# A change to a kernel

A Trainium2 kernel in Tile. Each change is traced through the code before it is run; then its result is given, and at the end why.

## The inputs

From the reference program:

~~~python
D_MODEL = 1024
BATCH = 1
SEQ = 512
DEPTH = 2
HEAD_DIM = 64
N_HEADS_A = D_MODEL // HEAD_DIM
WIDTH_A = N_HEADS_A * HEAD_DIM
N_Q_HEADS_B = D_MODEL // HEAD_DIM
N_KV_HEADS_B = 4
GROUP_B = N_Q_HEADS_B // N_KV_HEADS_B
WIDTH_B = N_Q_HEADS_B * HEAD_DIM
KV_WIDTH_B = N_KV_HEADS_B * HEAD_DIM
WINDOW = 128
Q_BLOCK = 128
ROT_DIM = HEAD_DIM // 4
ROPE_THETA = 500000.0
EPS = 1e-6
N_A_LAYERS = DEPTH // 2
N_B_LAYERS = DEPTH - N_A_LAYERS
DEPTH_2 = 1
D_MIX = D_MODEL
HG_HEADS = 4
HG_DK = 128
HG_DV = 128
HG_WIDTH = HG_HEADS * HG_DV
HG_CHUNK = 64
SA_HEADS = 4
SA_HEAD_DIM = 64
SA_WIDTH = SA_HEADS * SA_HEAD_DIM
IDX_HEADS = 8
IDX_DIM = 32
IDX_TOPK_MAX = 256
IDX_TOPK_DIV = 4
CV_WIDTH = D_MIX - HG_WIDTH - SA_WIDTH
CV_WIDTH_FILTER = 31
D_FF = 4 * D_MODEL
N_MOD = 6
NEG_BIG = -1e30
TINY = 1e-30
D_IN = sum(IN_SIZES)
_drawn_inputs = setup_inputs
def setup_inputs(seed=0):
    out = dict(first_inputs(seed))
    for name, value in second_inputs(seed + 1).items():
        if name != "x":
            out[name + "_2"] = value
    return out
def setup_inputs(seed=0):
    import zlib
    import numpy as np
    out = dict(_drawn_inputs(seed))
    spreads = {}
    factors = {'norm_a_g': 7.429,
     'b_forget': 4.405,
     'qnorm_a_g': 8.0,
     'knorm_a_g': 8.0,
     'kv_norm_g': 8.0,
     'knorm_b_g': 8.0,
     'norm_b_g': 8.0,
     'qnorm_b_g': 8.0,
     'sinks': 64.0,
     'norm_mix_w_2': 31.368,
     'hg_onorm_w_2': 64.0,
     'cv_b_2': 200.0,
     'cv_ln_w_2': 200.0,
     'cv_ln_b_2': 200.0,
     'ada_b_2': 7.212,
     'norm_mlp_w_2': 8.0,
     'cv_w_2': 12.502,
     'mlp_w1_2': 7.846,
     'mlp_w2_2': 7.245}
    for name, (base, spread) in spreads.items():
        noise = np.random.default_rng([zlib.crc32(name.encode()), seed]).standard_normal(out[name].shape)
        drawn = base * np.exp(spread * noise) if base else spread * noise
        out[name] = __import__('jax').numpy.asarray(drawn.astype(out[name].dtype))
    for name, factor in factors.items():
        out[name] = (out[name] * factor).astype(out[name].dtype)
    return out
~~~

## The kernel

This version passes the check below. Parts that the changes do not touch are left out, as marked.

~~~python
from contextlib import ExitStack
import numpy as np
import concourse.bass as bass
import concourse.tile as tile
from concourse import mybir
from concourse._compat import with_exitstack
F32 = mybir.dt.float32
F32R = mybir.dt.float32r
BF16 = mybir.dt.bfloat16
U8 = mybir.dt.uint8
I32 = mybir.dt.int32
AF = mybir.ActivationFunctionType
ALU = mybir.AluOpType
AX = mybir.AxisListType
PSUM = bass.MemoryType.PSUM
DRAM = bass.MemoryType.DRAM
EPS = 1e-6
BIG = 1e30
NEG_BIG = -1e30
TINY = 1e-30
MAGIC = 12582912.0
COLS = {}
# ... lines 23 to 27 left out
NCOLS = _n
ROWS = {}
# ... lines 30 to 34 left out
NROWS = _n
CONST = {}
_n = 0
for _name, _w in (("ident", 128), ("causal", 128), ("band", 256), ("lev", 896)):
    CONST[_name] = (_n, _w)
    _n += _w
NCONST = _n
def _two_pi_parts():
    rest, parts = 2 * np.pi, []
    for _ in range(4):
        e = np.floor(np.log2(rest))
        c = np.floor(rest / 2.0 ** (e - 11)) * 2.0 ** (e - 11)
        parts.append(float(c))
        rest -= c
    return parts
@with_exitstack
def decoder_kernel(ctx: ExitStack, tc: tile.TileContext, a: dict, out: bass.AP, upto="all"):
    nc = tc.nc
    te, ve, ac, gp, sy = nc.tensor, nc.vector, nc.scalar, nc.gpsimd, nc.sync
    const = ctx.enter_context(tc.tile_pool(name="const", bufs=1))
    s8 = ctx.enter_context(tc.tile_pool(name="s8", bufs=10))
    wpool = ctx.enter_context(tc.tile_pool(name="wpool", bufs=1))
    work = ctx.enter_context(tc.tile_pool(name="work", bufs=1))
    small = ctx.enter_context(tc.tile_pool(name="small", bufs=1))
    psum = ctx.enter_context(tc.tile_pool(name="psum", bufs=1, space=PSUM))
    dram = ctx.enter_context(tc.tile_pool(name="dram", bufs=1, space=DRAM))
    def S8(shape, dt, name):
        return s8.tile(shape, dt, name=name, tag="s8")
    def W2(name, shape=(128, 512), dt=F32, tag="w2"):
        return work.tile(list(shape), dt, name=name, tag=tag, bufs={"w2": 8, "pt": 3}[tag])
    def S4(shape, name, dt=F32):
        return work.tile(list(shape), dt, name=name, tag="s4", bufs=7)
    def U4(name):
        return S4([128, 1024], name)
    def after(i, dep):
        tc.add_manual_dep(i.ins, dep.ins.name, mybir.DependencyInfo(mybir.DependencyClass.NoSync,
                          mybir.DependencyReason.DATA), reason="not before it is needed")
    def R4(name):
        return work.tile([128, 1024], F32, name=name, tag="r4", bufs=3)
    def SM(w, name):
        return small.tile([128, w], F32, name=name, tag=f"sm{w}", bufs=12 if w <= 8 else 6)
    def PM(name, shape=(128, 512), tag="mm"):
        return psum.tile(list(shape), F32, name=name, tag=tag, bufs={"mm": 3, "ss": 2, "tt": 2, "oo": 1}[tag])
    def ts(eng, o, i, s1, op0, s2=None, op1=None, **kw):
        if op1 is None:
            eng.tensor_scalar(o, i, s1, None, op0=op0, **kw)
        else:
            eng.tensor_scalar(o, i, s1, s2, op0=op0, op1=op1, **kw)
    def tt(eng, o, x, y, op):
        eng.tensor_tensor(o, x, y, op=op)
    def stt(o, x, s, y, op0, op1, **kw):
        ve.scalar_tensor_tensor(o, x, s, y, op0=op0, op1=op1, **kw)
    cst = const.tile([128, 512], F32, name="cst")
    sy.dma_start(cst, a["const"][:, 0:512])
    cols = const.tile([128, NCOLS], F32, name="cols")
    sy.dma_start(cols, a["cols"])
    for _c in ("qga", "qgb"):
        _o = COLS[_c][0]
        ve.tensor_scalar(cols[:, _o:_o + 1], cols[:, _o:_o + 1], -0.125, None, op0=ALU.mult)
    ident = cst[:, 0:128]
    causal = cst[:, 128:256]
    band = cst[:, 256:512]
    def col(name, j=0, n=1):
        o = COLS[name][0]
        return cols[:, o + j:o + j + n]
    def row_dma(dst, name, j=0, n=None):
        o, w = ROWS[name]
        n = w if n is None else n
        src = a["rows"][0:1, o + j:o + j + n]
        sy.dma_start(dst, src.to_broadcast([128, n]))
    rsm = const.tile([128, 88], F32, name="rsm")
    row_dma(rsm[:, 0:16], "sink")
    row_dma(rsm[:, 16:80], "ropeg")
    row_dma(rsm[:, 80:88], "freq")
    pos_i = const.tile([128, 4], I32, name="pos_i")
    sy.dma_start(pos_i, a["pos"])
    identb = const.tile([128, 128], BF16, name="identb")
    ve.tensor_copy(identb, ident)
    causb = const.tile([128, 128], BF16, name="causb")
    ve.tensor_copy(causb, causal)
    mhalf = const.tile([128, 16], F32, name="mhalf")
    gp.memset(mhalf, -0.5)
    ones1 = const.tile([128, 1], F32, name="ones1")
    gp.memset(ones1, 1.0)
    reset = const.tile([128, 512], F32, name="reset")
    gp.memset(reset, 1.0)
    gp.memset(reset.rearrange("p (c t) -> p c t", t=64)[:, :, 0:1], 0.0)
    def rstd(ss, w, n, name):
        m = SM(w, name + "m")
        ts(ve, m, ss, 1.0 / n, ALU.mult, EPS, ALU.add)
        r = SM(w, name + "r")
        tt(gp, r, m, mhalf[:, 0:w], ALU.pow)
        return r
    ropes = {}
    def rope_tables():
        pf = SM(4, "pf")
        ve.tensor_copy(pf, pos_i)
        ang = SM(32, "ang")
        tt(ve, ang.rearrange("p (t j) -> p t j", j=8), pf[:, :, None].to_broadcast([128, 4, 8]),
           rsm[:, None, 80:88].to_broadcast([128, 4, 8]), ALU.mult)
        n = SM(32, "n")
        ts(ve, n, ang, 1.0 / (2 * np.pi), ALU.mult, MAGIC, ALU.add)
        ts(ve, n, n, MAGIC, ALU.subtract)
        nh = SM(32, "nh")
        ts(ve, nh, n, 1.0 / 2048, ALU.mult, MAGIC, ALU.add)
        ts(ve, nh, nh, MAGIC, ALU.subtract, 2048.0, ALU.mult)
        nl = SM(32, "nl")
        tt(ve, nl, n, nh, ALU.subtract)
        r = ang
        for c in _two_pi_parts():
            for part in (nh, nl):
                r2 = SM(32, "rr")
                stt(r2, part, -c, r, ALU.mult, ALU.add)
                r = r2
        lim = 3.1415925
        rs = SM(32, "rs")
        ts(ve, rs, r, lim, ALU.min, -lim, ALU.max)
        rc = SM(32, "rc")
        ts(ve, rc, r, float(np.pi / 2), ALU.add)
        m = SM(32, "mm_")
        ts(ve, m, rc, float(np.pi), ALU.is_gt)
        rc2 = SM(32, "rc2")
        stt(rc2, m, float(-2 * np.pi), rc, ALU.mult, ALU.add)
        rc3 = SM(32, "rc3")
        ts(ve, rc3, rc2, lim, ALU.min, -lim, ALU.max)
        sn = SM(32, "sn")
        ac.activation(sn, rs, AF.Sin)
        cs = SM(32, "cs")
        ac.activation(cs, rc3, AF.Sin)
        sn3 = sn.rearrange("p (t j) -> p t j", j=8)
        cs3 = cs.rearrange("p (t j) -> p t j", j=8)
        for w, nm in ((0, "q"), (1, "k")):
            g1 = rsm[:, None, 16 + 32 * w:24 + 32 * w].to_broadcast([128, 4, 8])
            g2 = rsm[:, None, 24 + 32 * w:32 + 32 * w].to_broadcast([128, 4, 8])
            tab = const.tile([128, 4, 2, 2, 8], F32, name="rope" + nm)
            tt(ve, tab[:, :, 0, 0], cs3, g1, ALU.mult)
            tt(ve, tab[:, :, 0, 1], sn3, g1, ALU.mult)
            tt(ve, tab[:, :, 1, 1], cs3, g2, ALU.mult)
            stt(tab[:, :, 1, 0], sn3, -1.0, g2, ALU.mult, ALU.mult)
            ropes[nm] = tab
    rope_tables()
    def load_group(src, c=512, g=None, lo=ve):
        res = []
        for half in range(2):
            for q in range(2):
                r = wpool.tile([128, 2, c], F32, name="raw", tag="raw", bufs=2)
                sy.dma_start(r, src[:, 4 * half + 2 * q:4 * half + 2 * q + 2, :])
                wh = wpool.tile([128, 2, c], F32R, name="wh", tag="wh", bufs=5)
                wl = wpool.tile([128, 2, c], F32R, name="wl", tag="wl", bufs=5)
                if g is None:
                    ac.activation(wh, r, AF.Copy)
                    tt(lo, wl, r, wh.bitcast(F32), ALU.subtract)
                else:
                    for k in range(2):
                        kk = 4 * half + 2 * q + k
                        ac.activation(wh[:, k], r[:, k], AF.Identity, scale=g[:, kk:kk + 1])
                        stt(wl[:, k], r[:, k], g[:, kk:kk + 1], wh[:, k].bitcast(F32), ALU.mult, ALU.subtract)
                res.append((wh, wl))
        return res
    def mm3(o, pairs):
        n = len(pairs)
        for i, ((lh, ll), (rh, rl)) in enumerate(pairs):
            te.matmul(o, lh, rh, start=i == 0, stop=False)
            te.matmul(o, lh, rl, start=False, stop=False)
            te.matmul(o, ll, rh, start=False, stop=i == n - 1)
    def gemm_t(xt, w, tb, o):
        xh, xl = xt
        mm3(o, [((xh[k // 4][:, k % 4, tb * 128:tb * 128 + 128], xl[k // 4][:, k % 4, tb * 128:tb * 128 + 128]),
                 (w[k // 2][0][:, k % 2], w[k // 2][1][:, k % 2])) for k in range(8)])
    def gemm_w(xt, w, c0, m, o):
        xh, xl = xt
        mm3(o, [((w[k // 2][0][:, k % 2, c0:c0 + m], w[k // 2][1][:, k % 2, c0:c0 + m]),
                 (xh[k // 4][:, k % 4], xl[k // 4][:, k % 4])) for k in range(8)])
    def new_xt(name):
        return ([S8([128, 4, 512], F32R, name + f"h{i}") for i in range(2)],
                [S8([128, 4, 512], F32R, name + f"l{i}") for i in range(2)])
    def split_ps(xh, xl, ps):
        ac.activation(xh, ps, AF.Copy)
        tt(ve, xl, ps, xh.bitcast(F32), ALU.subtract)
    def to_xt(xt, u, tb):
        for q in range(2):
            pt = PM("pt", (128, 4, 128), "tt")
            for k in range(4):
                te.transpose(pt[:, k], u[:, (4 * q + k) * 128:(4 * q + k + 1) * 128], ident)
            split_ps(xt[0][q][:, :, tb * 128:tb * 128 + 128], xt[1][q][:, :, tb * 128:tb * 128 + 128], pt)
    def norm_r(h, u, name):
        ss = SM(1, name + "s")
        ac.activation(u, h, AF.Square, accum_out=ss)
        return rstd(ss, 1, 1024, name)
    mod = const.tile([128, 48], F32, name="mod")
    ada = {"j": 0}
    def ada_step(n=1):
        if ada["j"] == 0:
            crow = U4("crow")
            row_dma(crow, "c")
            cact = R4("cact")
            ac.activation(cact, crow, AF.Tanh, scale=0.5)
            stt(cact, cact, 1.0, crow, ALU.add, ALU.mult)
            ts(ve, cact, cact, 0.5, ALU.mult)
            ada["c"] = cact
        for j in range(ada["j"], min(48, ada["j"] + n)):
            w = R4("adaw")
            sy.dma_start(w, a["ada"][j])
            ve.tensor_tensor_reduce(w, w, ada["c"], 1.0, 0.0, op0=ALU.mult, op1=ALU.add, accum_out=mod[:, j:j + 1])
            ada["j"] = j + 1
    hd = {}
    for nm in ("a", "b", "c"):
        hd[nm] = dram.tile([128, 4, 1024], F32, name="hd" + nm)
    cd = dram.tile([16, 512], F32, name="cd")
    nag = R4("nag")
    row_dma(nag, "nag")
    xta = new_xt("xa")
    for tb in range(4):
        xx = U4("xx")
        sy.dma_start(xx, a["x"][tb])
        u = U4("u")
        r = norm_r(xx, u, "na")
        stt(u, xx, r, nag, ALU.mult, ALU.mult)
        to_xt(xta, u, tb)
    wf = load_group(a["wf"], 16)
    pf_ = PM("pf_")
    gemm_w(xta, wf, 0, 16, pf_[0:16])
    z = W2("z")
    ac.activation(z[0:16], pf_[0:16], AF.Identity, bias=col("bf")[0:16])
    ab = W2("ab")
    ac.activation(ab[0:16], z[0:16], AF.Abs)
    uu = W2("uu")
    ac.activation(uu[0:16], ab[0:16], AF.Exp, scale=-1.0)
    dd = W2("dd")
    ts(ve, dd[0:16], uu[0:16], 2.0, ALU.add)
    ve.reciprocal(dd[0:16], dd[0:16])
    sA = W2("sA")
    tt(ve, sA[0:16], uu[0:16], dd[0:16], ALU.mult)
    sq_ = W2("sq_")
    tt(ve, sq_[0:16], sA[0:16], sA[0:16], ALU.mult)
    pq = W2("pq")
    ts(ve, pq[0:16], sq_[0:16], 1.0 / 17, ALU.mult)
    for c in (15, 13, 11, 9, 7, 5, 3):
        stt(pq[0:16], pq[0:16], 1.0 / c, sq_[0:16], ALU.add, ALU.mult)
    stt(pq[0:16], pq[0:16], 1.0, sA[0:16], ALU.add, ALU.mult)
    ts(ve, pq[0:16], pq[0:16], 2.0, ALU.mult)
    stt(z[0:16], z[0:16], 0.0, pq[0:16], ALU.min, ALU.subtract)
    cc = W2("cc")
    ve.tensor_tensor_scan(cc[0:16], ones1[0:16].to_broadcast([16, 512]), z[0:16], 0.0, op0=ALU.mult, op1=ALU.add)
    ac.dma_start(cd, cc[0:16])
    def headnorm(ps, nh, name):
        sq = W2("sq")
        ac.activation(sq[:, :nh * 64], ps, AF.Square)
        ss = SM(8, name + "s")
        ve.tensor_reduce(ss[:, :nh], sq[:, :nh * 64].rearrange("p (h d) -> p h d", d=64), axis=AX.X, op=ALU.add)
        m = SM(8, name + "m")
        ts(ve, m[:, :nh], ss[:, :nh], 1.0 / 64, ALU.mult, EPS, ALU.add)
        r = SM(8, name + "r")
        tt(gp, r[:, :nh], m[:, :nh], mhalf[:, :nh], ALU.pow)
        qn = W2("qn")
        tt(ve, qn[:, :nh * 64].rearrange("p (h d) -> p h d", d=64), ps.rearrange("p (h d) -> p h d", d=64),
           r[:, :nh, None].to_broadcast([128, nh, 64]), ALU.mult)
        return qn
    def qk_group(xt, w, gcol, dst):
        for tb in range(4):
            ps = PM("psq")
            gemm_t(xt, w, tb, ps)
            qn = headnorm(ps, 8, "hn")
            ada_step()
            pt = PM("pt", (128, 4, 128), "tt")
            for p in range(4):
                te.transpose(pt[:, p], qn[:, p * 128:(p + 1) * 128], ident)
            ac.activation(dst[:, :, tb * 128:(tb + 1) * 128], pt, AF.Identity, scale=gcol)
    def v_group(xt, w, dst, c=512):
        for tb in range(4):
            ps = PM("psv")
            gemm_t(xt, w, tb, ps[:, :c])
            ac.activation(dst[:, tb], ps[:, :c], AF.Copy)
            ada_step()
    def prob(S, pos_row, n, init, nm, l, name):
        Sp = W2("Sp")
        ve.tensor_tensor_reduce(Sp[:, :n], S, pos_row, 1.0, init, op0=ALU.add, op1=ALU.min, accum_out=nm)
        P = W2("P")
        ac.activation(P[:, :n], Sp[:, :n], AF.Exp, bias=nm, scale=-1.0, accum_out=l)
        return P
    def normalise(P, l):
        rl = SM(1, "rl")
        ve.reciprocal(rl, l)
        gp.tensor_scalar(P, P, rl, 1.0, op0=ALU.mult, op1=ALU.mult)
    cnt = [0]
    def evac(o, i):
        cnt[0] += 1
        if cnt[0] % 2:
            ac.activation(o, i, AF.Copy)
        else:
            ve.tensor_copy(o, i)
    def fox_pair(qT, kT, v, p, pos_of, O):
        for i in range(4):
            n = 128 * (i + 1)
            PT = []
            for s in range(2):
                S = PM("S", tag="ss")
                pos_row, tri = pos_of(s, i)
                te.matmul(S[:, :n], qT[64 * s:64 * s + 64, p, i * 128:i * 128 + 128],
                          kT[64 * s:64 * s + 64, p, 0:n], start=True, stop=not tri)
                if tri:
                    te.matmul(S[:, n - 128:n], identb, causb, start=False, stop=True)
                nm, l = SM(1, "nm"), SM(1, "l")
                P = prob(S[:, :n], pos_row, n, 3e38, nm, l, "fx")
                normalise(P[:, :n], l)
                pt = PM("ptp", (128, 4, 128), "tt")
                for j in range(i + 1):
                    te.transpose(pt[:, j], P[:, j * 128:(j + 1) * 128], ident)
                T = W2("PT", (128, 4, 128), tag="pt")
                evac(T[:, :i + 1], pt[:, :i + 1])
                PT.append(T)
            for j in range(i + 1):
                for s in range(2):
                    te.matmul(O[64 * s:64 * s + 64, i * 128:(i + 1) * 128],
                              v[:, j, (2 * p + s) * 64:(2 * p + s + 1) * 64], PT[s][:, j],
                              start=j == 0, stop=j == i)
    def gate_unit(xt, w, c0):
        ps = PM("psg")
        gemm_w(xt, w, c0, 128, ps)
        t = W2("tg")
        ac.activation(t, ps, AF.Tanh, scale=0.5)
        y = W2("yg")
        return y, ve.scalar_tensor_tensor(y, t, 1.0, ps, op0=ALU.add, op1=ALU.mult)
    def finish_og(xt, k, o_ap, y):
        og = W2("og")
        stt(og, o_ap, 0.5, y, ALU.mult, ALU.mult)
        xh, xl = xt[0][k // 4][:, k % 4], xt[1][k // 4][:, k % 4]
        gp.tensor_scalar(xh, og, 1.0, 0.0, op0=ALU.mult, op1=ALU.add)
        tt(ve, xl, og, xh.bitcast(F32), ALU.subtract)
    xto = ([None, None], [None, None])
    osb = {}
    def gates(xt, wsrc, half, og, o_of, g=None):
        wg = load_group(wsrc, g=g)
        og[0][half] = S8([128, 4, 512], F32R, "ogh")
        og[1][half] = S8([128, 4, 512], F32R, "ogl")
        for m in range(4):
            y, last = gate_unit(xt, wg, 128 * m)
            ada_step()
            finish_og(og, 4 * half + m, o_of(m), y)
        return last
    for half in range(2):
        wq = load_group(a["wa"][3 * half])
        qT = S8([128, 4, 512], F32, "qT")
        qk_group(xta, wq, col("qga"), qT)
        wk = load_group(a["wa"][3 * half + 1])
        kT = S8([128, 4, 512], F32, "kT")
        qk_group(xta, wk, col("kga"), kT)
        wv = load_group(a["wa"][3 * half + 2])
        v = S8([128, 4, 512], F32, "v")
        v_group(xta, wv, v)
        for p in range(4):
            ck = S4([128, 2, 512], "ck")
            for s in range(2):
                h = 8 * half + 2 * p + s
                ac.dma_start(ck[:, s], cd[h:h + 1, :].to_broadcast([128, 512]))
            O = PM("O", tag="oo")
            fox_pair(qT, kT, v, p, lambda s, i: (ck[:, s, :128 * (i + 1)], True), O)
            if p % 2 == 0:
                osb[half, p // 2] = S4([128, 2, 512], "osb")
            ac.activation(osb[half, p // 2][:, p % 2], O, AF.Copy)
    for half in range(2):
        lastg = gates(xta, a["wa"][6 + half], half, xto, lambda m: osb[half, m // 2][:, m % 2])
    def residual(xt, wname, src, dst, late, gcast=None, then=None):
        hs = [S8([128, 2, 1024], F32, "hres") for _ in range(2)]
        for i in range(2):
            for j in range(2):
                after(sy.dma_start(hs[i][:, j], src(2 * i + j)), late)
        for cg in range(2):
            w = load_group(a[wname][cg])
            for tb in range(4):
                ps = PM("pso")
                gemm_t(xt, w, tb, ps)
                hv = hs[tb // 2][:, tb % 2, cg * 512:(cg + 1) * 512]
                if gcast is None:
                    tt(ve, hv, ps, hv, ALU.add)
                else:
                    t = W2("gm")
                    tt(ve, t, ps, gcast[:, cg * 512:(cg + 1) * 512], ALU.mult)
                    tt(gp, hv, t, hv, ALU.add)
                if cg == 1:
                    if dst is not None:
                        ac.dma_start(dst[:, tb], hs[tb // 2][:, tb % 2])
                    then(tb, hs[tb // 2][:, tb % 2])
    xtb = new_xt("xb")
    def after_a(tb, h):
        if upto == "A":
            sy.dma_start(out[tb], h)
            return
        u = U4("ub")
        r = norm_r(h, u, "nb")
        ts(ve, u, h, r, ALU.mult)
        to_xt(xtb, u, tb)
    residual(xto, "woa", lambda tb: a["x"][tb], hd["a"], lastg, then=after_a)
    if upto == "A":
        return
    def rope(qn, nh, tab):
        q4 = qn[:, :nh * 64].rearrange("p (h d) -> p h d", d=64)
        U = W2("ropeu", (128, 8, 2, 8))
        V = W2("ropev", (128, 8, 2, 8))
        for x0, t, o in ((0, 0, U), (8, 1, V)):
            tt(gp, o[:, :nh], q4[:, :, None, x0:x0 + 8].to_broadcast([128, nh, 2, 8]),
               tab[:, None, t].to_broadcast([128, nh, 2, 8]), ALU.mult)
        tt(gp, q4[:, :, 0:16], U[:, :nh].rearrange("p h a b -> p h (a b)"),
           V[:, :nh].rearrange("p h a b -> p h (a b)"), ALU.add)
    kvT = S8([128, 2, 2, 512], F32, "kvT")
    kTb = kvT[:, 0]
    vb = kvT[:, 1].rearrange("p m (t c) -> p (m t) c", c=256)
    wkv = load_group(a["wkv"], g=col("kvg", 0, 8))
    for tb in range(4):
        ps = PM("pskv")
        gemm_t(xtb, wkv, tb, ps)
        kn = headnorm(ps[:, 0:256], 4, "hk")
        ac.activation(vb[:, tb], ps[:, 256:512], AF.Copy)
        rope(kn, 4, ropes["k"][:, tb])
        pt = PM("pt", (128, 4, 128), "tt")
        for m in range(2):
            te.transpose(pt[:, m], kn[:, m * 128:(m + 1) * 128], ident)
        ac.activation(kTb[:, :, tb * 128:(tb + 1) * 128], pt[:, :2], AF.Identity, scale=col("kgb"))
    nsink = const.tile([128, 16], F32, name="nsink")
    ts(ve, nsink, rsm[:, 0:16], -1.0, ALU.mult)
    nbg = col("nbg", 0, 8)
    xto = ([None, None], [None, None])
    OT = {}
    for m in range(2):
        wq = load_group(a["wb"][m], g=nbg)
        qT = S8([128, 4, 512], F32, "qTb")
        for tb in range(4):
            ps = PM("psq")
            gemm_t(xtb, wq, tb, ps)
            qn = headnorm(ps, 8, "hn")
            rope(qn, 8, ropes["q"][:, tb])
            pt = PM("pt", (128, 4, 128), "tt")
            for p in range(4):
                te.transpose(pt[:, p], qn[:, p * 128:(p + 1) * 128], ident)
            ac.activation(qT[:, :, tb * 128:(tb + 1) * 128], pt, AF.Identity, scale=col("qgb"))
        for i in range(2):
            OT[m, i] = S4([128, 2, 512], "OT")
        for n in range(4):
            k0, nk = (0, 128) if n == 0 else ((n - 1) * 128, 256)
            nm, l = SM(8, "nm8"), SM(8, "l8")
            Ps = [S4([128, 4, 256], "Pb") for _ in range(2)]
            for s in range(2):
                for i2 in range(2):
                    S = PM("S", (128, 2, 256), tag="ss")
                    for ii in range(2):
                        i = 2 * i2 + ii
                        te.matmul(S[:, ii, :nk], qT[64 * s:64 * s + 64, i, n * 128:n * 128 + 128],
                                  kTb[64 * s:64 * s + 64, m, k0:k0 + nk], start=True, stop=True)
                    for ii in range(2):
                        i = 2 * i2 + ii
                        j = s * 4 + i
                        Sp = W2("Spb")
                        ve.tensor_tensor_reduce(Sp[:, :nk], S[:, ii, :nk], band[:, 256 - nk:256], 1.0,
                                                nsink[:, m * 8 + j:m * 8 + j + 1], op0=ALU.add, op1=ALU.min,
                                                accum_out=nm[:, j:j + 1])
                        ac.activation(Ps[s][:, i, :nk], Sp[:, :nk], AF.Exp, bias=nm[:, j:j + 1], scale=-1.0,
                                      accum_out=l[:, j:j + 1])
            e = SM(8, "e8")
            tt(ve, e, nm, rsm[:, m * 8:m * 8 + 8], ALU.add)
            ac.activation(e, e, AF.Exp)
            rl = SM(8, "rl8")
            tt(ve, rl, l, e, ALU.add)
            ve.reciprocal(rl, rl)
            O = PM("Ob", (128, 4, 128), tag="oo")
            nkb = nk // 128
            PTs = {}
            for s in range(2):
# ... lines 502 to 504 left out
                for kb in range(nkb):
                    pt = PM("ptp", (128, 4, 128), "tt")
                    for i in range(4):
                        te.transpose(pt[:, i], Ps[s][:, i, kb * 128:kb * 128 + 128], ident)
                    T = W2("PT", (128, 4, 128), tag="pt")
                    evac(T, pt)
                    PTs[s, kb] = T
            for kb in range(nkb):
                for s in range(2):
                    g = 2 * m + s
                    te.matmul(O[64 * s:64 * s + 64], vb[:, n - nkb + 1 + kb, g * 64:g * 64 + 64],
                              PTs[s, kb], start=kb == 0, stop=kb == nkb - 1)
            for i in range(2):
                evac(OT[m, i][:, :, n * 128:(n + 1) * 128], O[:, 2 * i:2 * i + 2])
    for m in range(2):
        lastg = gates(xtb, a["wb"][2 + m], m, xto, lambda i: OT[m, i // 2][:, i % 2], g=nbg)
    ada_step(48)
    tt(ve, mod, mod, col("adab", 0, 48), ALU.add)
    def mod_row(part, name, w=None):
        r = R4(name)
        if w is not None:
            row_dma(r, w)
        for q in range(2):
# ... lines 528 to 540 left out
    def after_b(tb, h):
        if upto == "B":
            sy.dma_start(out[tb], h)
            return
        u = U4("uc")
        r = norm_r(h, u, "nc")
        stt(u, h, r, A1, ALU.mult, ALU.mult)
        tt(gp, u, u, sh1, ALU.add)
        to_xt(xtc, u, tb)
# ... lines 550 to 552 left out
    levm = const.tile([128, 7, 128], U8, name="levm")
# ... lines 554 to 559 left out
        ps = PM("psi")
# ... lines 561 to 564 left out
    for tb in range(4):
        ps = PM("psv2")
# ... lines 567 to 571 left out
    def score(tb):
# ... lines 573 to 575 left out
        for h in range(8):
            S = PM("Si", tag="ss")
# ... lines 578 to 607 left out
    for tb in (1, 2, 3):
# ... lines 609 to 612 left out
        ps = PM("psqk")
# ... lines 614 to 616 left out
    glu = S4([128, 2, 542], "glu")
# ... lines 618 to 620 left out
        ps = PM("psc")
# ... lines 622 to 635 left out
    lb = const.tile([128, 4], F32, name="lb")
    tt(ve, lb, lbt, lbt, ALU.subtract)
    oml = const.tile([128, 4], F32, name="oml")
    ts(ve, oml, lb, -1.0, ALU.mult, 1.0, ALU.add)
    onr = const.tile([128, 512], F32, name="onr")
# ... lines 641 to 643 left out
    def hg_project(hh):
# ... lines 645 to 648 left out
        for j in range(2):
# ... lines 650 to 652 left out
            E = W2("E")
# ... lines 654 to 676 left out
        for tb in range(4):
# ... lines 678 to 685 left out
    def hg_head(h, kG, qv, gv, gg):
# ... lines 687 to 703 left out
        AT = W2("AT", (128, 4, 128), tag="pt")
        OFF = S4([128, 6, 128], "OFF")
        ps = PM("psA", (128, 4, 128), "ss")
# ... lines 707 to 709 left out
        for lev in range(9):
# ... lines 711 to 713 left out
            X = W2("X")
            if lev < 6:
                ref = vw(G)[:, :, 0, b - 1:b].to_broadcast([128, npair, b])
                tt(ve, vw(X)[:, :, 1], vw(G)[:, :, 1], ref, ALU.subtract)
                tt(ve, vw(X)[:, :, 0], ref, vw(G)[:, :, 0], ALU.subtract)
            else:
                nb = b // 64
                v5 = lambda t: t.rearrange("p (n s c t) -> p n s c t", s=2, c=nb, t=64)
                ofv = of[:, (lev - 6) * 8:(lev - 6) * 8 + 8].rearrange("p (n s c) -> p n s c", s=2, c=nb)
                for n_ in range(npair):
                    tt(ve, v5(X)[:, n_, 1], v5(G)[:, n_, 1],
                       ofv[:, n_, 1, :, None].to_broadcast([128, nb, 64]), ALU.add)
                    tt(ve, v5(X)[:, n_, 0], ofv[:, n_, 0, :, None].to_broadcast([128, nb, 64]),
                       v5(G)[:, n_, 0], ALU.subtract)
            ac.activation(X, X, AF.Exp)
            tt(ve, vw(X)[:, :, 1], vw(q)[:, :, 1], vw(X)[:, :, 1], ALU.mult)
            tt(gp, vw(X)[:, :, 0], vw(k)[:, :, 0], vw(X)[:, :, 0], ALU.mult)
            ps = PM("psA", (128, 4, 128), "ss")
            if lev < 7:
                for c in range(4):
                    x = X[:, c * 128:(c + 1) * 128]
                    te.matmul(ps[:, c], x, x, start=True, stop=True)
                ve.copy_predicated(AT, levm[:, lev:lev + 1].to_broadcast([128, 4, 128]), ps)
            elif lev == 7:
                for c in range(2):
                    te.matmul(ps[:, c], X[:, 256 * c:256 * c + 128], X[:, 256 * c + 128:256 * c + 256],
                              start=True, stop=True)
                ac.activation(OFF[:, 0:2], ps[:, 0:2], AF.Copy)
            else:
                for c in range(2):
                    te.matmul(ps[:, 2 * c:2 * c + 2], X[:, 128 * c:128 * c + 128], X[:, 256:512],
                              start=True, stop=True)
                ac.activation(OFF[:, 2:6], ps, AF.Copy)
        off = {(0, 1): 0, (2, 3): 1, (0, 2): 2, (0, 3): 3, (1, 2): 4, (1, 3): 5}
        O = PM("Oh", (128, 4, 128), tag="oo")
        for i in range(4):
            for j in range(i + 1):
                te.matmul(O[:, i], AT[:, i] if i == j else OFF[:, off[j, i]], gv[:, j, jj * 128:(jj + 1) * 128],
                          start=j == 0, stop=j == i)
        sq = W2("sq")
# ... lines 754 to 757 left out
        on = W2("on", (128, 4, 128))
        tt(ve, on, O, r[:, :, None].to_broadcast([128, 4, 128]), ALU.mult)
        tt(gp, on, on, gg[:, :, jj * 128:(jj + 1) * 128], ALU.mult)
        pt = PM("pth", (128, 4, 128), "tt")
        for tb in range(4):
            te.transpose(pt[:, tb], on[:, tb], ident)
        evac(mixa[:, h], pt.rearrange("p a b -> p (a b)"))
    hg0 = hg_project(0)
    for p in range(2):
        O = PM("Od", tag="oo")
        fox_pair(sqk[:, 0:2], sqk[:, 2:4], svw, p,
                 lambda s, i: (causal, False) if i == 0 else (pos_m[i], False), O)
        evac(mixb[:, p], O)
    cv = S4([128, 2, 512], "cv")
    for m in range(2):
        w0 = COLS["cvw"][0] + 31 * m
        if m == 0:
            ts(ve, cv[:, m], glu[:, m, 0:512], cols[:, w0:w0 + 1], ALU.mult)
        else:
            ac.activation(cv[:, m], glu[:, m, 0:512], AF.Copy, scale=cols[:, w0:w0 + 1])
        for j in range(1, 31):
            g, wj = glu[:, m, j:j + 512], cols[:, w0 + j:w0 + j + 1]
            if m == 0:
                stt(cv[:, m], g, wj, cv[:, m], ALU.mult, ALU.add)
            else:
                t = W2("tap")
                ac.activation(t, g, AF.Copy, scale=wj)
                tt(gp, cv[:, m], cv[:, m], t, ALU.add)
        ac.activation(cv[:, m], cv[:, m], AF.Identity, bias=col("cvb", m), scale=0.5)
    ct = S4([128, 4, 256], "ct")
    for q in range(2):
        pt = PM("ptc", (128, 2, 2, 128), "tt")
        for t2 in range(2):
            for m in range(2):
                tb = 2 * q + t2
                te.transpose(pt[:, t2, m], cv[:, m, tb * 128:(tb + 1) * 128], ident)
        for t2 in range(2):
            tb = 2 * q + t2
            st = SM(6, "bst")
            x = pt[:, t2].rearrange("p a b -> p (a b)")
# ... lines 798 to 803 left out
            tt(gp, rr, vr, mhalf[:, 0:1], ALU.pow)
            ts(ve, ct[:, tb], x, mv[:, 0:1], ALU.subtract, rr, ALU.mult)
    for m in range(2):
        pt = PM("ptd", (128, 4, 128), "tt")
        for tb in range(4):
            te.transpose(pt[:, tb], ct[:, tb, m * 128:(m + 1) * 128], ident)
        zz = W2("zz")
        ac.activation(zz, pt.rearrange("p a b -> p (a b)"), AF.Identity, bias=col("lnb", m), scale=col("lnw", m))
        th = W2("th")
        ac.activation(th, zz, AF.Tanh, scale=0.5)
        ts(ve, zz, zz, 0.5, ALU.mult)
        stt(mixb[:, 2 + m], th, 1.0, zz, ALU.add, ALU.mult)
    hg1 = hg_project(1)
    for h in range(2):
# ... lines 818 to 821 left out
    for q, mx in ((1, mixb), (0, mixa)):
        for k in range(4):
            lastm = ac.activation(xtm[0][q][:, k], mx[:, k], AF.Copy)
            tt(ve, xtm[1][q][:, k], mx[:, k], xtm[0][q][:, k].bitcast(F32), ALU.subtract)
    g1 = mod_row(2, "g1")
    A2 = mod_row(4, "A2", "nmlp")
    sh2 = mod_row(3, "sh2")
    xtf = new_xt("xf")
    def after_c(tb, h):
        if upto == "C":
            sy.dma_start(out[tb], h)
            return
        u = U4("ud")
        r = norm_r(h, u, "nd")
        stt(u, h, r, A2, ALU.mult, ALU.mult)
        tt(gp, u, u, sh2, ALU.add)
        to_xt(xtf, u, tb)
# ... lines 839 to 887 left out
def _tform(w, c=512):
    w = w.reshape(8, 128, -1, c)
    return w.transpose(2, 1, 0, 3)
def _pc(v):
    return v.reshape(-1, 128).T
def _layout(i):
    f = np.float32
    A = {}
# ... lines 896 to 920 left out
    cols = np.zeros((128, NCOLS), f)
    def put(name, v, rows=slice(None)):
        c, n = COLS[name]
        cols[rows, c:c + n] = v
    two = lambda g: np.tile(g.reshape(64), 2)[:, None]
# ... lines 926 to 940 left out
    def rput(name, v):
        c, n = ROWS[name]
        rows[0, c:c + n] = v.reshape(-1)
# ... lines 944 to 966 left out
def kernel(**inputs):
    import concourse.bacc as bacc
    from concourse.bass_utils import run_bass_kernel_spmd
    arrays = _layout({n: np.asarray(v) for n, v in inputs.items()})
    nc = bacc.Bacc("TRN2", target_bir_lowering=False, num_devices=1)
    aps = {n: nc.dram_tensor(f"in_{n}", v.shape, mybir.dt.from_np(v.dtype), kind="ExternalInput").ap()
           for n, v in arrays.items()}
    out = nc.dram_tensor("out_0", (4, 128, 1024), F32, kind="ExternalOutput").ap()
    with tile.TileContext(nc) as tc:
        decoder_kernel(tc, aps, out)
    r = run_bass_kernel_spmd(nc, [{f"in_{n}": v for n, v in arrays.items()}], core_ids=[0])
    return r.results[0]["out_0"].reshape(1, 512, 1024)
~~~

## The check

Each version is built for the chip and then run in the instruction-level simulator with its race detector on. The run must end, and the outputs must be finite and agree with the reference within bounds. A version can fail by a data race, a semaphore race, a deadlock, NaN or inf, wrong values, a read of memory that it has not written, or a refusal by the build. The simulator fills memory that was never written with NaN and refuses most reads of bytes that still belong to an earlier tile. Tile gives a tile its slot at its first write; tiles of one tag take their slots in the order in which the code first writes them, while other ready work may be reordered; a deadlock over slots is found when the kernel is built. The race detector takes semaphore waits and drains, with what follows from them, as order. Queue order serves between TensorE's matmuls and transposes, except in the row-tile case below; on another engine it does not order a compute instruction's write after an earlier compute instruction's read, whatever the distance. It also counts as data races, when nothing orders them, two engines on one PSUM bank and 32-partition quadrant, reads included; two matmuls from different row tiles of one tiling mode into one bank and quadrant; and two Pool instructions in which different Q7 cores both read or both write the same 16 partitions, the cores being counted from each operand's start partition. A wait on an engine's compute instruction covers its earlier compute instructions. Most reads of SBUF or PSUM bytes last written under another tensor's name are refused, padding included.

## Change 1, to the kernel above

~~~diff
--- before.py
+++ after.py
@@ -84,10 +84,14 @@
         eng.tensor_tensor(o, x, y, op=op)
     def stt(o, x, s, y, op0, op1, **kw):
         ve.scalar_tensor_tensor(o, x, s, y, op0=op0, op1=op1, **kw)
+    xs = []
+    for tb in range(4):
+        xs.append(U4("xx"))
+        sy.dma_start(xs[tb], a["x"][tb])
     cst = const.tile([128, 512], F32, name="cst")
-    sy.dma_start(cst, a["const"][:, 0:512])
+    ac.dma_start(cst, a["const"][:, 0:512])
     cols = const.tile([128, NCOLS], F32, name="cols")
-    sy.dma_start(cols, a["cols"])
+    ac.dma_start(cols, a["cols"])
     for _c in ("qga", "qgb"):
         _o = COLS[_c][0]
         ve.tensor_scalar(cols[:, _o:_o + 1], cols[:, _o:_o + 1], -0.125, None, op0=ALU.mult)
@@ -101,13 +105,13 @@
         o, w = ROWS[name]
         n = w if n is None else n
         src = a["rows"][0:1, o + j:o + j + n]
-        sy.dma_start(dst, src.to_broadcast([128, n]))
+        ac.dma_start(dst, src.to_broadcast([128, n]))
     rsm = const.tile([128, 88], F32, name="rsm")
     row_dma(rsm[:, 0:16], "sink")
     row_dma(rsm[:, 16:80], "ropeg")
     row_dma(rsm[:, 80:88], "freq")
     pos_i = const.tile([128, 4], I32, name="pos_i")
-    sy.dma_start(pos_i, a["pos"])
+    ac.dma_start(pos_i, a["pos"])
     identb = const.tile([128, 128], BF16, name="identb")
     ve.tensor_copy(identb, ident)
     causb = const.tile([128, 128], BF16, name="causb")
@@ -172,7 +176,6 @@
             tt(ve, tab[:, :, 1, 1], cs3, g2, ALU.mult)
             stt(tab[:, :, 1, 0], sn3, -1.0, g2, ALU.mult, ALU.mult)
             ropes[nm] = tab
-    rope_tables()
     def load_group(src, c=512, g=None, lo=ve):
         res = []
         for half in range(2):
@@ -245,38 +248,15 @@
     row_dma(nag, "nag")
     xta = new_xt("xa")
     for tb in range(4):
-        xx = U4("xx")
-        sy.dma_start(xx, a["x"][tb])
+        xx = xs[tb]
         u = U4("u")
         r = norm_r(xx, u, "na")
         stt(u, xx, r, nag, ALU.mult, ALU.mult)
         to_xt(xta, u, tb)
-    wf = load_group(a["wf"], 16)
-    pf_ = PM("pf_")
-    gemm_w(xta, wf, 0, 16, pf_[0:16])
-    z = W2("z")
-    ac.activation(z[0:16], pf_[0:16], AF.Identity, bias=col("bf")[0:16])
-    ab = W2("ab")
-    ac.activation(ab[0:16], z[0:16], AF.Abs)
-    uu = W2("uu")
-    ac.activation(uu[0:16], ab[0:16], AF.Exp, scale=-1.0)
-    dd = W2("dd")
-    ts(ve, dd[0:16], uu[0:16], 2.0, ALU.add)
-    ve.reciprocal(dd[0:16], dd[0:16])
-    sA = W2("sA")
-    tt(ve, sA[0:16], uu[0:16], dd[0:16], ALU.mult)
-    sq_ = W2("sq_")
-    tt(ve, sq_[0:16], sA[0:16], sA[0:16], ALU.mult)
-    pq = W2("pq")
-    ts(ve, pq[0:16], sq_[0:16], 1.0 / 17, ALU.mult)
-    for c in (15, 13, 11, 9, 7, 5, 3):
-        stt(pq[0:16], pq[0:16], 1.0 / c, sq_[0:16], ALU.add, ALU.mult)
-    stt(pq[0:16], pq[0:16], 1.0, sA[0:16], ALU.add, ALU.mult)
-    ts(ve, pq[0:16], pq[0:16], 2.0, ALU.mult)
-    stt(z[0:16], z[0:16], 0.0, pq[0:16], ALU.min, ALU.subtract)
-    cc = W2("cc")
-    ve.tensor_tensor_scan(cc[0:16], ones1[0:16].to_broadcast([16, 512]), z[0:16], 0.0, op0=ALU.mult, op1=ALU.add)
-    ac.dma_start(cd, cc[0:16])
+    pending = []
+    def flush():
+        while pending:
+            pending.pop(0)()
     def headnorm(ps, nh, name):
         sq = W2("sq")
         ac.activation(sq[:, :nh * 64], ps, AF.Square)
@@ -286,26 +266,71 @@
         ts(ve, m[:, :nh], ss[:, :nh], 1.0 / 64, ALU.mult, EPS, ALU.add)
         r = SM(8, name + "r")
         tt(gp, r[:, :nh], m[:, :nh], mhalf[:, :nh], ALU.pow)
-        qn = W2("qn")
-        tt(ve, qn[:, :nh * 64].rearrange("p (h d) -> p h d", d=64), ps.rearrange("p (h d) -> p h d", d=64),
-           r[:, :nh, None].to_broadcast([128, nh, 64]), ALU.mult)
-        return qn
-    def qk_group(xt, w, gcol, dst):
+        def scaled():
+            qn = W2("qn")
+            tt(ve, qn[:, :nh * 64].rearrange("p (h d) -> p h d", d=64), ps.rearrange("p (h d) -> p h d", d=64),
+               r[:, :nh, None].to_broadcast([128, nh, 64]), ALU.mult)
+            return qn
+        return scaled
+    def rope(qn, nh, tab):
+        q4 = qn[:, :nh * 64].rearrange("p (h d) -> p h d", d=64)
+        U = W2("ropeu", (128, 8, 2, 8))
+        V = W2("ropev", (128, 8, 2, 8))
+        for x0, t, o in ((0, 0, U), (8, 1, V)):
+            tt(gp, o[:, :nh], q4[:, :, None, x0:x0 + 8].to_broadcast([128, nh, 2, 8]),
+               tab[:, None, t].to_broadcast([128, nh, 2, 8]), ALU.mult)
+        tt(gp, q4[:, :, 0:16], U[:, :nh].rearrange("p h a b -> p h (a b)"),
+           V[:, :nh].rearrange("p h a b -> p h (a b)"), ALU.add)
+    def forget():
+        wf = load_group(a["wf"], 16)
+        pf_ = PM("pf_")
+        gemm_w(xta, wf, 0, 16, pf_[0:16])
+        z = W2("z")
+        ac.activation(z[0:16], pf_[0:16], AF.Identity, bias=col("bf")[0:16])
+        ab = W2("ab")
+        ac.activation(ab[0:16], z[0:16], AF.Abs)
+        uu = W2("uu")
+        ac.activation(uu[0:16], ab[0:16], AF.Exp, scale=-1.0)
+        dd = W2("dd")
+        ts(ve, dd[0:16], uu[0:16], 2.0, ALU.add)
+        ve.reciprocal(dd[0:16], dd[0:16])
+        sA = W2("sA")
+        tt(ve, sA[0:16], uu[0:16], dd[0:16], ALU.mult)
+        sq_ = W2("sq_")
+        tt(ve, sq_[0:16], sA[0:16], sA[0:16], ALU.mult)
+        pq = W2("pq")
+        ts(ve, pq[0:16], sq_[0:16], 1.0 / 17, ALU.mult)
+        for c in (15, 13, 11, 9, 7, 5, 3):
+            stt(pq[0:16], pq[0:16], 1.0 / c, sq_[0:16], ALU.add, ALU.mult)
+        stt(pq[0:16], pq[0:16], 1.0, sA[0:16], ALU.add, ALU.mult)
+        ts(ve, pq[0:16], pq[0:16], 2.0, ALU.mult)
+        stt(z[0:16], z[0:16], 0.0, pq[0:16], ALU.min, ALU.subtract)
+        cc = W2("cc")
+        ve.tensor_tensor_scan(cc[0:16], ones1[0:16].to_broadcast([16, 512]), z[0:16], 0.0, op0=ALU.mult, op1=ALU.add)
+        ac.dma_start(cd, cc[0:16])
+    def qk_group(xt, w, gcol, dst, tab=None, n=8, off=None):
         for tb in range(4):
             ps = PM("psq")
             gemm_t(xt, w, tb, ps)
-            qn = headnorm(ps, 8, "hn")
-            ada_step()
-            pt = PM("pt", (128, 4, 128), "tt")
-            for p in range(4):
-                te.transpose(pt[:, p], qn[:, p * 128:(p + 1) * 128], ident)
-            ac.activation(dst[:, :, tb * 128:(tb + 1) * 128], pt, AF.Identity, scale=gcol)
+            flush()
+            scaled = headnorm(ps[:, :n * 64], n, "hn")
+            if off is not None:
+                ac.activation(off[:, tb], ps[:, n * 64:], AF.Copy)
+            def finish(tb=tb, scaled=scaled):
+                qn = scaled()
+                if tab is not None:
+                    rope(qn, n, tab[:, tb])
+                pt = PM("pt", (128, 4, 128), "tt")
+                for p in range(n // 2):
+                    te.transpose(pt[:, p], qn[:, p * 128:(p + 1) * 128], ident)
+                ac.activation(dst[:, :, tb * 128:(tb + 1) * 128], pt[:, :n // 2], AF.Identity, scale=gcol)
+            pending.append(finish)
     def v_group(xt, w, dst, c=512):
         for tb in range(4):
             ps = PM("psv")
             gemm_t(xt, w, tb, ps[:, :c])
+            flush()
             ac.activation(dst[:, tb], ps[:, :c], AF.Copy)
-            ada_step()
     def prob(S, pos_row, n, init, nm, l, name):
         Sp = W2("Sp")
         ve.tensor_tensor_reduce(Sp[:, :n], S, pos_row, 1.0, init, op0=ALU.add, op1=ALU.min, accum_out=nm)
@@ -377,6 +402,8 @@
         qT = S8([128, 4, 512], F32, "qT")
         qk_group(xta, wq, col("qga"), qT)
         wk = load_group(a["wa"][3 * half + 1])
+        if half == 0:
+            forget()
         kT = S8([128, 4, 512], F32, "kT")
         qk_group(xta, wk, col("kga"), kT)
         wv = load_group(a["wa"][3 * half + 2])
@@ -392,6 +419,9 @@
             if p % 2 == 0:
                 osb[half, p // 2] = S4([128, 2, 512], "osb")
             ac.activation(osb[half, p // 2][:, p % 2], O, AF.Copy)
+            ada_step(3)
+            if half == 1 and p == 0:
+                rope_tables()
     for half in range(2):
         lastg = gates(xta, a["wa"][6 + half], half, xto, lambda m: osb[half, m // 2][:, m % 2])
     def residual(xt, wname, src, dst, late, gcast=None, then=None):
@@ -427,29 +457,11 @@
     residual(xto, "woa", lambda tb: a["x"][tb], hd["a"], lastg, then=after_a)
     if upto == "A":
         return
-    def rope(qn, nh, tab):
-        q4 = qn[:, :nh * 64].rearrange("p (h d) -> p h d", d=64)
-        U = W2("ropeu", (128, 8, 2, 8))
-        V = W2("ropev", (128, 8, 2, 8))
-        for x0, t, o in ((0, 0, U), (8, 1, V)):
-            tt(gp, o[:, :nh], q4[:, :, None, x0:x0 + 8].to_broadcast([128, nh, 2, 8]),
-               tab[:, None, t].to_broadcast([128, nh, 2, 8]), ALU.mult)
-        tt(gp, q4[:, :, 0:16], U[:, :nh].rearrange("p h a b -> p h (a b)"),
-           V[:, :nh].rearrange("p h a b -> p h (a b)"), ALU.add)
     kvT = S8([128, 2, 2, 512], F32, "kvT")
     kTb = kvT[:, 0]
     vb = kvT[:, 1].rearrange("p m (t c) -> p (m t) c", c=256)
     wkv = load_group(a["wkv"], g=col("kvg", 0, 8))
-    for tb in range(4):
-        ps = PM("pskv")
-        gemm_t(xtb, wkv, tb, ps)
-        kn = headnorm(ps[:, 0:256], 4, "hk")
-        ac.activation(vb[:, tb], ps[:, 256:512], AF.Copy)
-        rope(kn, 4, ropes["k"][:, tb])
-        pt = PM("pt", (128, 4, 128), "tt")
-        for m in range(2):
-            te.transpose(pt[:, m], kn[:, m * 128:(m + 1) * 128], ident)
-        ac.activation(kTb[:, :, tb * 128:(tb + 1) * 128], pt[:, :2], AF.Identity, scale=col("kgb"))
+    qk_group(xtb, wkv, col("kgb"), kTb, ropes["k"], 4, vb)
     nsink = const.tile([128, 16], F32, name="nsink")
     ts(ve, nsink, rsm[:, 0:16], -1.0, ALU.mult)
     nbg = col("nbg", 0, 8)
@@ -458,15 +470,9 @@
     for m in range(2):
         wq = load_group(a["wb"][m], g=nbg)
         qT = S8([128, 4, 512], F32, "qTb")
-        for tb in range(4):
-            ps = PM("psq")
-            gemm_t(xtb, wq, tb, ps)
-            qn = headnorm(ps, 8, "hn")
-            rope(qn, 8, ropes["q"][:, tb])
-            pt = PM("pt", (128, 4, 128), "tt")
-            for p in range(4):
-                te.transpose(pt[:, p], qn[:, p * 128:(p + 1) * 128], ident)
-            ac.activation(qT[:, :, tb * 128:(tb + 1) * 128], pt, AF.Identity, scale=col("qgb"))
+        qk_group(xtb, wq, col("qgb"), qT, ropes["q"])
+        if m == 0:
+            pass
         for i in range(2):
             OT[m, i] = S4([128, 2, 512], "OT")
         for n in range(4):
@@ -771,18 +777,9 @@
     cv = S4([128, 2, 512], "cv")
     for m in range(2):
         w0 = COLS["cvw"][0] + 31 * m
-        if m == 0:
-            ts(ve, cv[:, m], glu[:, m, 0:512], cols[:, w0:w0 + 1], ALU.mult)
-        else:
-            ac.activation(cv[:, m], glu[:, m, 0:512], AF.Copy, scale=cols[:, w0:w0 + 1])
+        ts(ve, cv[:, m], glu[:, m, 0:512], cols[:, w0:w0 + 1], ALU.mult)
         for j in range(1, 31):
-            g, wj = glu[:, m, j:j + 512], cols[:, w0 + j:w0 + j + 1]
-            if m == 0:
-                stt(cv[:, m], g, wj, cv[:, m], ALU.mult, ALU.add)
-            else:
-                t = W2("tap")
-                ac.activation(t, g, AF.Copy, scale=wj)
-                tt(gp, cv[:, m], cv[:, m], t, ALU.add)
+            stt(cv[:, m], glu[:, m, j:j + 512], cols[:, w0 + j:w0 + j + 1], cv[:, m], ALU.mult, ALU.add)
         ac.activation(cv[:, m], cv[:, m], AF.Identity, bias=col("cvb", m), scale=0.5)
     ct = S4([128, 4, 256], "ct")
     for q in range(2):
~~~

### Trace

1. The hunks in order.
 - `xs` takes four `U4("xx")` tiles (tag s4, 7 slots) at the top, loaded on the sync queue; `cst`, `cols`, `row_dma` and `pos_i` move to the ScalarE queue.
 - The early `rope_tables()` call goes; it is now called once in the fox loop at half 1, p 0.
 - The x loop uses `xs[tb]`.
 - The forget-gate block becomes `forget()`, called after wk's load at half 0. `pending` and `flush` are new.
 - `headnorm` returns a closure `scaled`; `rope` moves up unchanged.
 - `qk_group` gains `tab, n, off`, drops `ada_step()` and defers each block's tail as `finish`. `v_group` gains `flush()` and drops `ada_step()`.
 - `ada_step(3)` is added after each fox pair.
 - The wkv and wb loops become `qk_group` calls; after the wb call stands `if m == 0: pass`.
 - The m = 1 convolution moves from ScalarE/Pool to VectorE.

2. Top loads. s4 has 7 slots. Four go to xx, leaving three for `u`, which is released after its eight transposes. No other s4 tile is written before the x loop ends. The DMAs moved to ScalarE are plain fp32 or int32 copies; the Trainium skill puts plain copies on either of SP and ACT. Tile places the waits. This place closes.

3. `rope_tables()` late. Does anyone read `ropes` first? The first reader is `qk_group(xtb, wkv, col("kgb"), kTb, ropes["k"], 4, vb)`, after `residual`; the call runs at half 1, p 0, so the dictionary and both tables are filled. `mhalf`, `rsm` and `pos_i` are constants. Closed.

4. `forget()` and the weight slots. Tags wh and wl have 5 slots each. `wk = load_group(...)` takes four wh, held until the k gemms, which the code places after `forget()`. `wf = load_group(a["wf"], 16)` then asks for four more. Question: is there a cycle? One slot remains once wq's gemms end, and wf[0] takes it. wf[1] needs a release. If it had to come from wk, the k gemms would need mm slots beside `pf_` and q's deferred psq, whose `qn` comes behind `z` in w2 order; that would be a cycle.

5. Test of step 4: who last reads wf[0]? `gemm_w` is called once on wf, and `w[k // 2]` uses wf[0] only at k = 0 and 1, six matmuls. These need only wf[0], xta and the `pf_` slot. After them wf[0] is free and wf[1] takes its slot, through to wf[3]. The four tiles stream through one slot; the raw slots rotate likewise. mm holds q tb 3's psq plus `pf_`, two of three. Then `z` to `cc` are eight w2 tiles on eight slots, as in the old block. No cycle here.

6. `cd`: `ac.dma_start(cd, cc[0:16])` is issued in half 0 before the first `ck` load in the fox loop, and `cd` is one tile that Tile tracks. Closed.

7. Deferral in the first attention, with `pending` walked by hand. Group q: tb 0 gemm, flush of nothing, append 0; tb 1 gemm, flush 0, append 1; tb 2, flush 1; tb 3, flush 2, append 3. At the end [q3] remains. Group k: at tb 0, `gemm_t` then `flush()` runs q3; at the end [k3] remains. `v_group` tb 0 flushes k3. So qT and kT are complete before `fox_pair`, in both halves. The default arguments bind tb and scaled, and `dst` and `gcol` belong to that call. Closed.

8. wkv. `headnorm(ps[:, :256], 4)`; `off[:, tb]` is `vb[:, tb]`, 256 wide, against `ps[:, 256:]`, also 256. `pt[:, :2]` matches `kTb[:, :, 128]`. At the end [kv3] remains. Next comes `qk_group(xtb, wq, col("qgb"), qT, ropes["q"])` at m = 0: after its first gemm, `flush()` runs kv3. kTb is complete before the scores. Closed.

9. wb at m = 0. tb 1, 2 and 3 flush finishes 0, 1 and 2; at the end [qb3] remains. The code then goes to `if m == 0: pass`, the OT tiles and `for n in range(4)`. No flush stands there. Does any line before the n = 3 scores run qb3? `flush` appears only in `qk_group` and `v_group`, and the loop's printed lines call neither. Lines 502 to 504 are left out, but they belong to the version before the change, untouched, where `flush` and `pending` did not exist. They also stand after the score matmuls of the same n.

10. What n = 3 reads. `te.matmul(S[:, ii, :nk], qT[64 * s:64 * s + 64, i, n * 128:n * 128 + 128], ...)` takes columns 384 to 511 of all four rows of qT. Their only writer is `ac.activation(dst[:, :, tb * 128:(tb + 1) * 128], ...)` at tb = 3, inside qb3. Trips n = 0, 1 and 2 read columns 0 to 383, written by finishes 0, 1 and 2. At n = 3 the columns have not been written under this tile's name. The slot is one of ten s8 slots, which xta alone took four of and later groups reused, so the bytes belong to an earlier tile or were never written.

11. Could Tile put qb3 first? It is traced only when the m = 1 group calls `flush()` after its first gemm, so it counts as a write after the reads of n = 3 and waits for them. Reordering makes it no earlier. At m = 1 the last finish likewise stays in `pending` past the n loop, so the same columns of the second qT are read unwritten.

12. Does holding qb3 over the n loop lock slots at build? It holds one mm slot (no mm tile is written in that loop), one sm8 slot for `r`, and qT in s8. The loop writes four sm8 tiles per trip, sixteen in all, over the other eleven slots, each released within its trip; slots come from a free pool. s8 holds four xtb, kvT and two qT, seven of ten. At m = 1 the first gemm needs a second mm slot, and two are free. No cycle follows.

13. `ada_step(3)`: 24 steps in fox, 8 in the first gates, 8 in the second, then `ada_step(48)` ends it before `mod` is used. `cact` holds one r4 slot of three, as before. Convolution m = 1: in-place `stt` on VectorE with SBUF operands and a `[P, 1]` scalar, the form that m = 0 already used. Both close.

14. Weighing. The wf streaming and the held slots give no deadlock. The certain fault on every schedule is the missing drain of `pending` before the second attention: at m = 0, n = 3 the matmul reads qT columns 384 to 511 before any write. The simulator refuses such bytes, or they are NaN; the read itself comes first. The forecast is a failure by a read of unwritten or foreign memory.

Verdict before the run: it reads memory that it has not written, or goes out of bounds (chance of passing: 3 in 100).

### Result

The version read memory that it had not written, or went out of bounds.

~~~text
RuntimeError: Attempt to read data for sbuf tensor qTb_3684 (id: 820) accessed memory that's potentially conflicting with
  - ogh_2774 (line 62, id: 675)
~~~

## Trying a fix

Steps 9 to 11 found this fault: `qTb_3684` is the `qT` of the second attention, and `ogh_2774` the earlier s8 tile whose bytes lie under its unwritten columns. A repair can run the last `finish` before each `n` loop; one `flush()` there serves both values of `m`.

~~~diff
--- before.py
+++ after.py
@@ -472,6 +472,5 @@
         qT = S8([128, 4, 512], F32, "qTb")
         qk_group(xtb, wq, col("qgb"), qT, ropes["q"])
-        if m == 0:
-            pass
+        flush()
         for i in range(2):
             OT[m, i] = S4([128, 2, 512], "OT")
~~~

The drain writes columns 384 to 511 of each `qT` before any score matmul is traced, and `pending` is empty before both `n` loops. At m = 0 it adds no tile and frees the held `psq` sooner, so one of three mm slots is released earlier. The main risk is a fault that the refused read hid: a left-out line that calls `headnorm` and expects a tile, or a later race. The build succeeded, which speaks against the first. Chance of passing: 90 in 100.

The patched version passed the check.

The run confirms that one `flush()` before each `n` loop is enough; the patched version was not run on a chip. The patch cures the fault. It gives up only the deferral of each wb call's last tail, whose result the scores need. The deferrals of q3, k3 and kv3 stay, and the printed code shows no other place to mend. No run tested the hunks of change 1 singly.

## Why change 1 failed

The rule is the stated check: the simulator refuses most reads of bytes that still belong to an earlier tile.

In the kernel before the change the same matmul was safe, because the loop wrote all four blocks inline before it.

A chip would be harmed, by the code: at m = 0 the tail is traced later, so Tile orders its write after the read, and the scores of the last 128 queries use stale bytes (not run).

The trace in hindsight. The forecast was right. Steps 9 and 10 decided it: [qb3] left in `pending`, and n = 3 reading columns 384 to 511. Recounted: seven s4 slots less four xx leave three for the four `u` tiles; `z` to `cc` are eight w2 tiles; ada steps are 24 + 8 + 8 before `ada_step(48)`; sm8 takes four tiles a trip, sixteen in all; s8 holds at most seven of ten. All agree. Step 9 touches left-out lines but rests on their being untouched; that they follow the scores of their own n adds nothing, since on trips 0 to 2 they run before the n = 3 scores. Step 10 left open whether the bytes were foreign or never written; the message settles that they belonged to an earlier tile. The build reached a run, so no slot deadlock arose, as steps 5 and 12 said. The patched version passed whole, so the steps that closed the other hunks met no contradiction.

To carry over. When a loop's tail is deferred to a queue that only the next gemm group drains, check after each such group that a drain stands before the first reader of the last block, since the earlier blocks' drains hide the missing one.
